# Reordering the expert gather in the MoE phase: row-scale broadcast moved inside the first column group, generator yields after each group, and deferred h2 splits re-anchored

A Trainium2 kernel in Tile, reviewed for correctness before it was run.

## The reference

~~~python
import math
import jax
import jax.numpy as jnp
from jax import lax
import numpy as np
D_MODEL = 2048
BATCH = 1
SEQ = 256
DEPTH = 1
CHUNK = 64
Q_BLOCK = 128
EPS = 1e-6
SB_HEADS = 4
HEAD_DIM = 128
SB_WIDTH = SB_HEADS * HEAD_DIM
FOX_HEADS = 4
FOX_WIDTH = FOX_HEADS * HEAD_DIM
SSM_HEAD_DIM = 64
SSM_HEADS = 16
SSM_INNER = SSM_HEADS * SSM_HEAD_DIM
SSM_GROUPS = 2
SSM_STATE = 128
CONV_WIDTH = 4
SSM_CONV_DIM = SSM_INNER + 2 * SSM_GROUPS * SSM_STATE
N_BRANCH = 3
IN_PROJ_SIZES = (SB_WIDTH, SB_WIDTH, SB_WIDTH,
                 FOX_WIDTH, FOX_WIDTH, FOX_WIDTH, FOX_HEADS,
                 SSM_INNER, SSM_CONV_DIM, SSM_HEADS,
                 N_BRANCH * D_MODEL)
IN_PROJ_WIDTH = sum(IN_PROJ_SIZES)
N_EXPERTS = 16
N_EXPERT_GROUPS = 4
EXPERTS_PER_GROUP = N_EXPERTS // N_EXPERT_GROUPS
TOPK_GROUPS = 1
TOP_K = 2
D_FF_EXPERT = 1024
kernel_name = 'hybrid_sb_fox_ssd_moe_encoder'
def rms_norm(x, gain):
    xf = x.astype(jnp.float32)
    y = xf * lax.rsqrt(jnp.mean(xf * xf, axis=-1, keepdims=True) + EPS)
    return (y * gain.astype(jnp.float32)).astype(x.dtype)
def split_heads(u, n_heads):
    b, s, _ = u.shape
    return u.reshape(b, s, n_heads, -1)
def query_blocks(u):
    b, s = u.shape[:2]
    u = u.reshape((b, s // Q_BLOCK, Q_BLOCK) + u.shape[2:])
    return jnp.moveaxis(u, 1, 0)
def merge_query_blocks(u):
    u = jnp.moveaxis(u, 0, 1)
    return u.reshape((u.shape[0], -1) + u.shape[3:])
def stick_breaking_attention(q, k, v):
    s_len, d = q.shape[1], q.shape[-1]
    scale = d ** -0.5
    k_pos = jnp.arange(s_len)
    def block(args):
        q_blk, blk = args
        q_pos = blk * Q_BLOCK + jnp.arange(Q_BLOCK)
        z = jnp.einsum('bqhd,bkhd->bhqk', q_blk, k).astype(jnp.float32) * scale
        past = k_pos[None, :] < q_pos[:, None]
        log_keep = jnp.where(past, jax.nn.log_sigmoid(-z), 0.0)
        suffix = lax.cumsum(log_keep, axis=3, reverse=True)
        between = jnp.concatenate([suffix[..., 1:], jnp.zeros_like(suffix[..., :1])], axis=-1)
        weight = jnp.where(past, jnp.exp(jax.nn.log_sigmoid(z) + between), 0.0)
        return jnp.einsum('bhqk,bkhd->bqhd', weight.astype(v.dtype), v)
    n_blk = s_len // Q_BLOCK
    out = lax.map(block, (query_blocks(q), jnp.arange(n_blk)))
    return merge_query_blocks(out)
def forgetting_attention(q, k, v, log_f):
    s_len, d = q.shape[1], q.shape[-1]
    scale = d ** -0.5
    k_pos = jnp.arange(s_len)
    f_cum = lax.cumsum(log_f.astype(jnp.float32), axis=1)
    f_key = jnp.swapaxes(f_cum, 1, 2)[:, :, None, :]
    def block(args):
        q_blk, fq_blk, blk = args
        q_pos = blk * Q_BLOCK + jnp.arange(Q_BLOCK)
        logits = (jnp.einsum('bqhd,bkhd->bhqk', q_blk, k).astype(jnp.float32) * scale
                  + jnp.swapaxes(fq_blk, 1, 2)[..., None] - f_key)
        mask = k_pos[None, :] <= q_pos[:, None]
        p = jax.nn.softmax(jnp.where(mask, logits, -jnp.inf), axis=-1)
        return jnp.einsum('bhqk,bkhd->bqhd', p.astype(v.dtype), v)
    n_blk = s_len // Q_BLOCK
    out = lax.map(block, (query_blocks(q), query_blocks(f_cum), jnp.arange(n_blk)))
    return merge_query_blocks(out)
def causal_depthwise_conv(u, w, bias):
    width, ch = w.shape
    out = lax.conv_general_dilated(u, w[:, None, :], window_strides=(1,),
                                   padding=[(width - 1, 0)],
                                   dimension_numbers=('NWC', 'WIO', 'NWC'),
                                   feature_group_count=ch)
    return out + bias
def ssd_chunked(x, dt, a, b_mat, c_mat):
    bsz, s_len, n_h, p = x.shape
    g, n = b_mat.shape[-2:]
    hg = n_h // g
    nc = s_len // CHUNK
    xc = (x * dt[..., None]).reshape(bsz, nc, CHUNK, g, hg, p)
    log_a = (dt * a).reshape(bsz, nc, CHUNK, g, hg)
    bc = b_mat.reshape(bsz, nc, CHUNK, g, n)
    cc = c_mat.reshape(bsz, nc, CHUNK, g, n)
    a_cum = lax.cumsum(log_a, axis=2)
    idx = jnp.arange(CHUNK)
    causal = (idx[:, None] >= idx[None, :])[:, :, None, None]
    seg = a_cum[:, :, :, None] - a_cum[:, :, None, :]
    decay = jnp.exp(jnp.where(causal, seg, -jnp.inf))
    cb = jnp.einsum('bclgn,bcsgn->bclsg', cc, bc)
    y_diag = jnp.einsum('bclsg,bclsgh,bcsghp->bclghp', cb, decay, xc)
    to_end = jnp.exp(a_cum[:, :, -1:] - a_cum)
    states = jnp.einsum('bclgn,bclgh,bclghp->bcghpn', bc, to_end, xc)
    chunk_decay = jnp.exp(a_cum[:, :, -1])
    def step(h, inp):
        st, dec = inp
        return h * dec[..., None, None] + st, h
    h0 = jnp.zeros_like(states[:, 0])
    _, h_in = lax.scan(step, h0, (jnp.moveaxis(states, 1, 0), jnp.moveaxis(chunk_decay, 1, 0)))
    h_in = jnp.moveaxis(h_in, 0, 1)
    y_off = jnp.einsum('bclgn,bcghpn,bclgh->bclghp', cc, h_in, jnp.exp(a_cum))
    return (y_diag + y_off).reshape(bsz, s_len, n_h, p)
def mamba2_mixer(z, xbc, dt_raw, conv_w, conv_b, dt_bias, a_log, d_skip, g_norm):
    b, s, _ = z.shape
    xbc = jax.nn.silu(causal_depthwise_conv(xbc, conv_w, conv_b))
    xs, b_mat, c_mat = jnp.split(xbc, [SSM_INNER, SSM_INNER + SSM_GROUPS * SSM_STATE], axis=-1)
    x_h = xs.reshape(b, s, SSM_HEADS, SSM_HEAD_DIM)
    dt = jax.nn.softplus((dt_raw + dt_bias).astype(jnp.float32))
    a = -jnp.exp(a_log.astype(jnp.float32))
    y = ssd_chunked(x_h, dt, a,
                    b_mat.reshape(b, s, SSM_GROUPS, SSM_STATE),
                    c_mat.reshape(b, s, SSM_GROUPS, SSM_STATE))
    y = y + d_skip.astype(jnp.float32)[:, None] * x_h
    y = y.reshape(b, s, SSM_INNER).astype(z.dtype)
    return rms_norm(y * jax.nn.silu(z), g_norm)
def grouped_moe(h, w_router, b_router, w_gate, w_up, w_down):
    b, s, d = h.shape
    t = h.reshape(b * s, d)
    n_tok = t.shape[0]
    affinity = jax.nn.sigmoid((t @ w_router).astype(jnp.float32))
    sel = (affinity + b_router.astype(jnp.float32)).reshape(n_tok, N_EXPERT_GROUPS, EXPERTS_PER_GROUP)
    group_score = lax.top_k(sel, 2)[0].sum(-1)
    _, g_idx = lax.top_k(group_score, TOPK_GROUPS)
    group_mask = jax.nn.one_hot(g_idx, N_EXPERT_GROUPS, dtype=jnp.float32).sum(1) > 0
    masked = jnp.where(group_mask[:, :, None], sel, -jnp.inf).reshape(n_tok, N_EXPERTS)
    _, e_idx = lax.top_k(masked, TOP_K)
    w_sel = jnp.take_along_axis(affinity, e_idx, axis=-1)
    w_sel = w_sel / jnp.sum(w_sel, axis=-1, keepdims=True)
    combine = jnp.sum(jax.nn.one_hot(e_idx, N_EXPERTS, dtype=jnp.float32) * w_sel[..., None], axis=1)
    combine = combine.astype(t.dtype)
    y = jnp.zeros_like(t)
    for e in range(N_EXPERTS):
        act = jax.nn.silu(t @ w_gate[e]) * (t @ w_up[e])
        y = y + combine[:, e:e + 1] * (act @ w_down[e])
    return y.reshape(b, s, d)
def setup_inputs(seed: int = 0) -> dict:
    key = jax.random.key(seed)
    ks = iter(jax.random.split(key, 40))
    L, D, E, F = DEPTH, D_MODEL, N_EXPERTS, D_FF_EXPERT
    def nrm(shape, scale):
        return jax.random.normal(next(ks), shape, jnp.float32) * scale
    x = nrm((BATCH, SEQ, D), 1.0)
    c = nrm((BATCH, D), 1.0)
    w_ada = nrm((L, D, 6 * D), 0.5 * D ** -0.5)
    b_ada = nrm((L, 6 * D), 0.02)
    g_norm_mix = 1.0 + nrm((L, D), 0.02)
    w_in = nrm((L, D, IN_PROJ_WIDTH), D ** -0.5)
    b_fgate = 3.0 + nrm((L, FOX_HEADS), 0.5)
    g_q_fox = 1.0 + nrm((L, HEAD_DIM), 0.02)
    g_k_fox = 1.0 + nrm((L, HEAD_DIM), 0.02)
    conv_w = nrm((L, CONV_WIDTH, SSM_CONV_DIM), CONV_WIDTH ** -0.5)
    conv_b = nrm((L, SSM_CONV_DIM), 0.02)
    dt0 = jnp.exp(jax.random.uniform(next(ks), (L, SSM_HEADS), jnp.float32,
                                     math.log(1e-3), math.log(1e-1)))
    dt_bias = dt0 + jnp.log(-jnp.expm1(-dt0))
    a_log = jnp.log(jax.random.uniform(next(ks), (L, SSM_HEADS), jnp.float32, 1.0, 16.0))
    d_skip = 1.0 + nrm((L, SSM_HEADS), 0.02)
    g_ssm_norm = 1.0 + nrm((L, SSM_INNER), 0.02)
    w_branch_sb = nrm((L, SB_WIDTH, D), SB_WIDTH ** -0.5)
    w_branch_fox = nrm((L, FOX_WIDTH, D), FOX_WIDTH ** -0.5)
    w_branch_ssm = nrm((L, SSM_INNER, D), SSM_INNER ** -0.5)
    w_out = nrm((L, D, D), D ** -0.5)
    g_norm_ffn = 1.0 + nrm((L, D), 0.02)
    w_router = nrm((D, E), D ** -0.5)
    b_router = nrm((E,), 0.01)
    w_e_gate = nrm((L, E, D, F), D ** -0.5)
    w_e_up = nrm((L, E, D, F), D ** -0.5)
    w_e_down = nrm((L, E, F, D), F ** -0.5)
    return {'x': x, 'c': c, 'w_ada': w_ada, 'b_ada': b_ada, 'g_norm_mix': g_norm_mix,
            'w_in': w_in, 'b_fgate': b_fgate, 'g_q_fox': g_q_fox, 'g_k_fox': g_k_fox,
            'conv_w': conv_w, 'conv_b': conv_b, 'dt_bias': dt_bias, 'a_log': a_log,
            'd_skip': d_skip, 'g_ssm_norm': g_ssm_norm, 'w_branch_sb': w_branch_sb,
            'w_branch_fox': w_branch_fox, 'w_branch_ssm': w_branch_ssm, 'w_out': w_out,
            'g_norm_ffn': g_norm_ffn, 'w_router': w_router, 'b_router': b_router,
            'w_e_gate': w_e_gate, 'w_e_up': w_e_up, 'w_e_down': w_e_down}
def reference(x, c, w_ada, b_ada, g_norm_mix, w_in, b_fgate, g_q_fox, g_k_fox,
              conv_w, conv_b, dt_bias, a_log, d_skip, g_ssm_norm, w_branch_sb,
              w_branch_fox, w_branch_ssm, w_out, g_norm_ffn, w_router, b_router,
              w_e_gate, w_e_up, w_e_down):
    b, s, d = x.shape
    offsets = []
    acc = 0
    for size in IN_PROJ_SIZES[:-1]:
        acc += size
        offsets.append(acc)
    cond = jax.nn.silu(c)
    for layer in range(DEPTH):
        mod = (cond @ w_ada[layer] + b_ada[layer])[:, None, :]
        shift_m, scale_m, gate_m, shift_f, scale_f, gate_f = jnp.split(mod, 6, axis=-1)
        h = rms_norm(x, g_norm_mix[layer]) * (1.0 + scale_m) + shift_m
        (sb_q, sb_k, sb_v, fx_q, fx_k, fx_v, fx_f,
         ssm_z, ssm_xbc, ssm_dt, gate_logits) = jnp.split(h @ w_in[layer], offsets, axis=-1)
        o_sb = stick_breaking_attention(split_heads(sb_q, SB_HEADS), split_heads(sb_k, SB_HEADS),
                                        split_heads(sb_v, SB_HEADS)).reshape(b, s, SB_WIDTH)
        log_f = jax.nn.log_sigmoid((fx_f + b_fgate[layer]).astype(jnp.float32))
        o_fox = forgetting_attention(rms_norm(split_heads(fx_q, FOX_HEADS), g_q_fox[layer]),
                                     rms_norm(split_heads(fx_k, FOX_HEADS), g_k_fox[layer]),
                                     split_heads(fx_v, FOX_HEADS), log_f).reshape(b, s, FOX_WIDTH)
        o_ssm = mamba2_mixer(ssm_z, ssm_xbc, ssm_dt, conv_w[layer], conv_b[layer],
                             dt_bias[layer], a_log[layer], d_skip[layer], g_ssm_norm[layer])
        gates = jax.nn.sigmoid(gate_logits).reshape(b, s, N_BRANCH, d)
        merged = (gates[:, :, 0] * (o_sb @ w_branch_sb[layer])
                  + gates[:, :, 1] * (o_fox @ w_branch_fox[layer])
                  + gates[:, :, 2] * (o_ssm @ w_branch_ssm[layer]))
        x = x + gate_m * (merged @ w_out[layer])
        h = rms_norm(x, g_norm_ffn[layer]) * (1.0 + scale_f) + shift_f
        x = x + gate_f * grouped_moe(h, w_router, b_router, w_e_gate[layer],
                                     w_e_up[layer], w_e_down[layer])
    return x
_drawn_inputs = setup_inputs
def setup_inputs(seed=0):
    import zlib
    import numpy as np
    out = dict(_drawn_inputs(seed))
    spreads = {}
    factors = {'g_norm_mix': 6.998,
     'b_fgate': 3.609,
     'g_q_fox': 8.0,
     'g_k_fox': 8.0,
     'conv_b': 27.495,
     'd_skip': 200.0,
     'g_ssm_norm': 33.844,
     'g_norm_ffn': 6.646,
     'b_router': 6.77}
    for name, (base, spread) in spreads.items():
        noise = np.random.default_rng([zlib.crc32(name.encode()), seed]).standard_normal(out[name].shape)
        drawn = base * np.exp(spread * noise) if base else spread * noise
        out[name] = jnp.asarray(drawn.astype(out[name].dtype))
    for name, factor in factors.items():
        out[name] = (out[name] * factor).astype(out[name].dtype)
    return out
~~~

## The kernel before

This version passed the check below.

Parts that the change does not touch are left out, as marked.

~~~python
import math
from contextlib import ExitStack, contextmanager, nullcontext
import concourse.bass as bass
import concourse.tile as tile
from concourse import mybir
from concourse.masks import make_identity
from concourse._compat import with_exitstack
F32 = mybir.dt.float32
F32R = mybir.dt.float32r
BF16 = mybir.dt.bfloat16
U32 = mybir.dt.uint32
I32 = mybir.dt.int32
AF = mybir.ActivationFunctionType
ALU = mybir.AluOpType
AX = mybir.AxisListType
PSUM = bass.MemoryType.PSUM
DRAM = bass.MemoryType.DRAM
P = 128
D = 2048
KD = D // P
S = 256
NT = S // P
EPS = 1e-6
NH = 4
SSM_H = 16
SSM_I = 1024
CONV = 1536
NE = 16
FF = 1024
CAP = 64
C_SBQ, C_SBK, C_SBV = 0, 512, 1024
C_FXQ, C_FXK, C_FXV, C_FXF = 1536, 2048, 2560, 3072
C_Z, C_XBC, C_DT, C_GATE = 3076, 4100, 5636, 5652
SCALE = 128 ** -0.5
NEG = -1.0e30
ADA1 = 1.1
ADA2 = 0.85
NAT = 3
ROT2 = 12
GR = ((0, 4), (4, 8), (8, 16))
MODN = (2, 2, 4, 4, 4)
MODR = (1.0, 1.2)
NRAWC = 1
NRAW2 = 3
NM = 4
NRAWB = 1
NRAW = 6
# ... lines 48 to 54 left out
):
# ... lines 56 to 62 left out
    def open_pool(**kw):
        st = ctx.enter_context(ExitStack())
        return st, st.enter_context(tc.tile_pool(**kw))
    const = ctx.enter_context(tc.tile_pool(name="const", bufs=1, side="left"))
    wraw = ctx.enter_context(tc.tile_pool(name="wraw", bufs=NRAW, side="left"))
    wspl = ctx.enter_context(tc.tile_pool(name="wspl", bufs=3, side="left"))
# ... lines 69 to 71 left out
    ident = const.tile([P, P], F32)
    make_identity(nc, ident)
    ones = const.tile([P, P], F32)
    dve.memset(ones, 1.0)
    def tri(name, op, on, scale=1, width=P, dt=F32, pl=None, bufs=None):
        t = (pl or ui).tile([P, width], dt, name=name, bufs=bufs)
# ... lines 78 to 84 left out
    nones = ui.tile([P, P], F32)
    dve.memset(nones, -1.0)
    ogt = ui.tile([P, 2 * P], F32)
    dve.memset(ogt[:, 0:P], 1.0)
    dve.tensor_copy(ogt[:, P:2 * P], gt)
    negm = ui.tile([P, P], F32)
# ... lines 91 to 93 left out
    R_GS, R_CB, R_CW, R_GQ, R_GK = 32, 40, 52, 100, 101
    crow = pre.tile([KD, P], F32)
    sp.dma_start(out=crow, in_=c[0].rearrange("(k p) -> k p", p=P))
    rows = pre.tile([P, 2, P], F32)
# ... lines 98 to 106 left out
    colt = ui.tile([P, 2, P], F32)
    cols = colt[:, 0, :]
    def bcast_row(name, src, n):
        t = const.tile([P, n], F32, name=name)
        pool.dma_start(out=t, in_=src.rearrange("(o n) -> o n", o=1).to_broadcast([P, n]))
        return t
    fb_b = bcast_row("fb_b", b_fgate[0], NH)
# ... lines 114 to 117 left out
    iota = const.tile([P, 2 * CAP], F32)
    pool.iota(iota.rearrange("p (a s) -> p a s", s=CAP), pattern=[[0, 2], [1, CAP]], base=1,
              channel_multiplier=0, allow_small_or_imprecise_dtypes=True)
    ecnt = const.tile([P, NE], F32)
    pool.iota(ecnt, pattern=[[-1, NE]], base=NE, channel_multiplier=0,
              allow_small_or_imprecise_dtypes=True)
    id2 = const.tile([P, P], F32)
    for i in range(2):
        dve.tensor_tensor(id2[:, i * CAP:(i + 1) * CAP], ident[:, 0:CAP], ident[:, CAP:P], op=ALU.add)
    modT = const.tile([P, 2, KD], F32)
    badT = colt[:, 1, 0:2 * KD].rearrange("p (v k) -> p v k", k=KD)
    g1T = colt[:, 1, 2 * KD:3 * KD]
    cs = const.tile([P, KD], F32)
    scl_m = const.tile([P, KD], F32)
    dram = ctx.enter_context(tc.tile_pool(name="dram", bufs=1, space=DRAM))
    sumd = dram.tile([4, D], F32)
    rowd = dram.tile([4, D], F32)
    lately = [None] * 3
    @contextmanager
    def behind_lately():
        with tc.issue_after(lately[0].ins), tc.issue_after(lately[1].ins), tc.issue_after(lately[2].ins):
            yield
    def split_w(raw, n=1024):
        ws = wspl.tile([P, 2, 1024], F32R, name="ws")
        h, l = ws[:, 0, :], ws[:, 1, :]
        lately[0] = act.copy(h[:, 0:n], raw)
        lately[1] = dve.tensor_tensor(l[:, 0:n], raw, h[:, 0:n].bitcast(F32), op=ALU.subtract)
        return h, l
    def split_to(h, l, src):
        act.copy(h, src)
        dve.tensor_tensor(l, src, h.bitcast(F32), op=ALU.subtract)
    def rsqrt(p, name, ms, n):
        v = p.tile([P, n], F32, name=name + "_v")
        rsqrt.first = dve.tensor_scalar(v, ms, EPS, None, op0=ALU.add)
        r = p.tile([P, n], F32, name=name + "_r")
        rsqrt.root = act.activation(r, v, AF.Sqrt)
        dve.reciprocal(r, r)
        u = p.tile([P, n], F32, name=name + "_u")
# ... lines 156 to 161 left out
    RAWNAME = {wspl: "ws"}
# ... lines 163 to 170 left out
    def raw_tile(pl=None):
# ... lines 172 to 174 left out
        t = pl.tile([P, 2048], F32, name=RAWNAME.get(pl, "wr"))
# ... lines 176 to 186 left out
    def mx():
        pl = mx_pools[nmx[0] % len(mx_pools)]
        nmx[0] += 1
        t = pl.tile([P, 512], F32, name="mx")
# ... lines 191 to 199 left out
    def ada_cols(c0, cn, acc, pl, behind):
        step = 1024 // cn
        nb, b0 = cn // P, c0 // P
        for k0 in range(0, KD, step):
            t = raw_tile(pl)
            w = t.rearrange("p (k v n) -> p k v n", v=2, n=cn)
            for v in range(2):
                sp.dma_start(out=w[:, :, v, :], in_=w_ada_v[:, k0:k0 + step, v * D + c0:v * D + c0 + cn])
            yield
            for j in range(step):
                k = k0 + j
                after = behind.get(k)
                with tc.issue_after(after.ins) if after else nullcontext():
                    if k == 0:
                        dve.tensor_scalar(acc, w[:, j], cs[:, k:k + 1], None, op0=ALU.mult)
# ... lines 215 to 218 left out
        for i in range(0, 2 * nb, 4):
            ps = mx()
            for j, (v, b) in enumerate(blocks[i:i + 4]):
                pe.matmul(ps[:, j * P:(j + 1) * P], lhsT=acc[:, v, b * P:(b + 1) * P], rhs=ones, start=True,
                          stop=True)
            m, bad = (modT[:, :, b0:b0 + nb], badT[:, :, b0:b0 + nb]) if nb <= 2 else \
# ... lines 225 to 230 left out
    def ada_rest():
        for v in (2, 4, 3, 5):
            for q in range(2):
                ac = ad.tile([P, 1024], F32, name="acc_r", bufs=2)
                for k0 in range(0, KD, 2):
                    w = load_w(w_ada_v, k0, 2, v * D + q * 1024, 1024)
                    yield
                    for j in range(2):
                        k = k0 + j
# ... lines 240 to 244 left out
                for i in range(2):
                    red = ad.tile([P, 512], F32, name="red")
# ... lines 247 to 250 left out
            mr = ad.tile([KD, 3, P], F32, name="red")
# ... lines 252 to 261 left out
    def ada_need(*vs):
        while not ada_have.issuperset(vs):
            next(ada_step.gen, 0)
    class Every:
        def __init__(self, gen):
            self.gen, self.t = gen, 0.0
        def __call__(self, n):
            self.t += n
            while self.t >= 1 and next(self.gen, 0) != 0:
                self.t -= 1
    ada_step = Every(ada_rest())
    def mm_tok(ps, xH, xL, kx, wH, wL, first, last, ts=range(NT)):
        for t in ts:
            o = ps[t] if isinstance(ps, list) else ps[:, t, :]
            a, b = xH[:, kx, t * P:(t + 1) * P], xL[:, kx, t * P:(t + 1) * P]
            pe.matmul(o, lhsT=a, rhs=wH, start=first, stop=False)
            pe.matmul(o, lhsT=a, rhs=wL, start=False, stop=False)
            lately[2] = pe.matmul(o, lhsT=b, rhs=wH, start=False, stop=last)
    def mm_ch(ps, nb, xH, xL, kx, wH, wL, first, last):
        for b in range(nb):
            o = ps[:, b, :]
            a, l = wH[:, b * P:(b + 1) * P], wL[:, b * P:(b + 1) * P]
            pe.matmul(o, lhsT=a, rhs=xH[:, kx, :], start=first and b % 2 == 0, stop=False,
                      skip_group_check=True)
            pe.matmul(o, lhsT=a, rhs=xL[:, kx, :], start=False, stop=False, skip_group_check=True)
            pe.matmul(o, lhsT=l, rhs=xH[:, kx, :], start=False, stop=last, skip_group_check=True)
    def as_mode(ps, mode):
        return ps if mode == "tok" else ps.rearrange("p t (b s) -> p (t b) s", s=S)
# ... lines 290 to 311 left out
    def dn_tile(pl):
        t = pl.tile([P, 2, 512], F32, name="dn")
        return t
    def project(view, ks, c0, mode, xH, xL, ada):
        pv = as_mode(dn_tile(dn_pool), mode)
        for k0 in range(ks[0], ks[1], 4):
            nk = min(4, ks[1] - k0)
            raw = load_w(view, k0, nk, c0, 512)
            mm_part(pv, mode, raw, k0, nk, xH, xL, ks[0], ks[1] - 1)
            ada()
        return pv
    hH = h_pool.tile([P, KD, S], F32R)
    hL = h_pool.tile([P, KD, S], F32R)
# ... lines 325 to 327 left out
    U = ui.tile([P, 12, S + 4], F32)
    z = ui.tile([P, NT, SSM_I], F32)
    pool.memset(U[:, :, 0:4], 0.0)
    fqT = fi.tile([P, NH, S], F32)
    fkT = fi.tile([P, NH, S], F32)
    fv = fi.tile([P, NT, 512], F32)
    qT = si.tile([P, NH, S], F32)
    kT = si.tile([P, NH, S], F32)
    v = si.tile([P, NT, 512], F32)
# ... lines 337 to 340 left out
    yT = pre.tile([P, KD, S], F32)
    def evac(dst, pv, g):
        if g == 0:
            act.copy(dst, pv)
        else:
            dve.tensor_tensor(dst, pv, dst, op=ALU.add)
    def modulation():
        k0 = 0
        for n in MODN:
            acc = pre.tile([P, 2, n * P], F32, name="acc", bufs=2)
            yield from ada_cols(k0 * P, n * P, acc, araw if k0 else None,
                                {0: rx_first, 3: dg_last} if k0 == 0 else {})
            dve.scalar_tensor_tensor(scl_m[:, k0:k0 + n], modT[:, 1, k0:k0 + n], 1.0,
# ... lines 354 to 360 left out
    xt = [araw.tile([P, D], F32, name="wr") for _ in range(NT)]
    for t in range(NT):
        sp.dma_start(out=xt[t], in_=x_v[:, t, :])
    msx = pre.tile([P, NT], F32)
    with tc.issue_after(silu.ins):
        for t in range(NT):
            act.activation(yT[:, 8 * t:8 * t + 8, :].rearrange("p k s -> p (k s)"), xt[t],
                           AF.Square, scale=D ** -0.5, accum_out=msx[:, t:t + 1])
    rx = rsqrt(pre, "rx", msx, NT)
    rx_first = rsqrt.first
    dg = U[:, 11, 4:S + 4].rearrange("p (t s) -> p t s", s=P)
    for t in range(NT):
        dg_last = dve.tensor_scalar(dg[:, t, :], ident, rx[:, t:t + 1], None, op0=ALU.mult)
    for k2 in range(KD // 2):
        ps = mx()
        for j in range(2):
            for t in range(NT):
                pe.matmul(ps[:, j * S + t * P:j * S + (t + 1) * P],
                          lhsT=xt[t][:, (2 * k2 + j) * P:(2 * k2 + j + 1) * P], rhs=dg[:, t, :],
                          start=True, stop=True)
        act.copy(yT[:, 2 * k2:2 * k2 + 2, :], ps.rearrange("p (k s) -> p k s", s=S))
    made = [0]
    mods = modulation()
    def first_set(g):
# ... lines 385 to 387 left out
        while k0 < kb:
            while made[0] <= k0:
                next(mods, 0)
            n = min(4, min(made[0], kb) - k0)
            for pv, (c0, m, _) in zip(tiles, set_sb):
# ... lines 393 to 406 left out
    NG = len(GR)
    for g in range(NG - 1):
        first_set(g)
        for st in (set_fx, set_xbc, set_z):
            other_set(g, st, lambda: mod_step(MODR[g]))
    first_set(NG - 1)
    cols_prep(0)
# ... lines 414 to 420 left out
    def out_tiles(n, k):
        op, out_pool = open_pool(name="out" + n, bufs=1, side="right")
        outps.append(op)
        oH[n] = out_pool.tile([P, k, S], F32R, name="oH" + n)
        oL[n] = out_pool.tile([P, k, S], F32R, name="oL" + n)
    out_tiles("sb", 4)
    sbp, sb = open_pool(name="sbp", bufs=1, side="right")
    Z = sb.tile([P, NH, 384], F32)
    sp_ = sb.tile([P, NH, 384], F32)
    ls = sb.tile([P, NH, 384], F32)
# ... lines 431 to 464 left out
    sip.close()
    other_set(NG - 1, set_fx, lambda: ada_step(ADA1))
    out_tiles("fx", 4)
    fxp, fx = open_pool(name="fxp", bufs=1, side="right")
# ... lines 469 to 479 left out
    smT = fx.tile([P, S], F32)
    act.copy(smT, ps_sm[:, 0:S])
    ps = mx()
    for t in range(NT):
        pe.transpose(ps[:, t * P:(t + 1) * P], smT[:, t * P:(t + 1) * P], ident)
    pst = ps[:, 0:S].rearrange("p (t n) -> p t n", n=P)
    sm = ui.tile([P, NT, 20], F32)
    smx = ui.tile([P, NT, 20], F32)
    smt = ui.tile([P, NT, 20], F32)
    smu = ui.tile([P, NT, 20], F32)
    dve.tensor_tensor(smx[:, :, 0:4], pst[:, :, 0:4],
                      fb_b.rearrange("p (o n) -> p o n", o=1).to_broadcast([P, NT, 4]), op=ALU.add)
    dve.tensor_scalar(smx[:, :, 0:4], smx[:, :, 0:4], -1.0, None, op0=ALU.mult)
    dve.tensor_tensor(smx[:, :, 4:20], pst[:, :, 4:20],
                      dtb_b.rearrange("p (o n) -> p o n", o=1).to_broadcast([P, NT, SSM_H]), op=ALU.add)
    sm_abs = act.activation(smt, smx, AF.Abs)
    act.activation(smt, smt, AF.Exp, scale=-1.0)
# ... lines 497 to 505 left out
    lf = ui.tile([P, NT, NH], F32)
    dve.tensor_scalar(lf, sm[:, :, 0:4], -1.0, None, op0=ALU.mult)
    dt_ = sm[:, :, 4:20]
    la = ui.tile([P, NT, SSM_H], F32)
    with tc.issue_after(sm_abs.ins):
        act.activation(alog_b, alog_b, AF.Exp)
    dve.scalar_tensor_tensor(la, dt_, -1.0,
                             alog_b.rearrange("p (o n) -> p o n", o=1).to_broadcast([P, NT, SSM_H]),
                             op0=ALU.mult, op1=ALU.mult)
    sq = fx.tile([P, NH, S], F32)
    gqs = const.tile([P, 1], F32)
    dve.tensor_scalar(gqs, cols[:, R_GQ:R_GQ + 1], SCALE, None, op0=ALU.mult)
    msq = fx.tile([P, 16], F32)
    for i, src in enumerate((fqT, fkT)):
        act.activation(sq, src, AF.Square, scale=P ** -0.5)
        for h2 in range(2):
            msp = mx()
            for j in range(4):
                pe.matmul(msp[:, j * P:(j + 1) * P],
                          lhsT=sq[:, 2 * h2 + j // 2, j % 2 * P:(j % 2 + 1) * P], rhs=ones, start=True,
                          stop=True)
            dve.tensor_copy(msq[:, i * 8 + h2 * 4:i * 8 + h2 * 4 + 4],
                            msp.rearrange("p (j s) -> p j s", s=P)[:, :, 0])
    rq = rsqrt(fx, "rq", msq, 16)
    for i, (src, g) in enumerate(((fqT, gqs), (fkT, cols[:, R_GK:R_GK + 1]))):
        for h2 in range(2):
            ps = mx()
            for j in range(4):
                n = i * 8 + h2 * 4 + j
                pe.matmul(ps[:, j * P:(j + 1) * P], lhsT=rq[:, n:n + 1].to_broadcast([P, P]), rhs=ident,
                          start=True, stop=True)
            sv = src[:, 2 * h2:2 * h2 + 2, :].rearrange("p h s -> p (h s)")
            dve.scalar_tensor_tensor(sv, sv, g, ps, op0=ALU.mult, op1=ALU.mult)
    pT = fx.tile([P, NH, 384], F32)
    fst = fx.tile([P, NH, NT, 3], F32)
    rg0 = fx.tile([P, NH, P], F32)
    rg1 = fx.tile([P, NH, S], F32)
# ... lines 543 to 545 left out
    for h in range(NH):
        pr = fx.tile([P, 384], F32, name="pr", bufs=2)
# ... lines 548 to 553 left out
        pe.matmul(ps[:, P:384], lhsT=le, rhs=rg1[:, h, :], start=False, stop=False)
        pe.matmul(ps[:, P:S], lhsT=ones, rhs=rg0[:, h, :], start=False, stop=False)
        pe.matmul(ps[:, S:384], lhsT=ident, rhs=negm, start=False, stop=True)
        for t, (a, b) in enumerate(((0, P), (P, 384))):
            m = fst[:, h, t, 0:1]
            dve.tensor_reduce(m, ps[:, a:b], axis=AX.X, op=ALU.max, negate=True)
            act.activation(pr[:, a:b], ps[:, a:b], AF.Exp, bias=m, accum_out=fst[:, h, t, 1:2])
            dve.reciprocal(fst[:, h, t, 2:3], fst[:, h, t, 1:2])
            dve.tensor_scalar(pr[:, a:b], pr[:, a:b], fst[:, h, t, 2:3], None, op0=ALU.mult)
        ps2 = mx()
        for a in range(3):
            pe.transpose(ps2[:, a * P:(a + 1) * P], pr[:, a * P:(a + 1) * P], ident)
        act.copy(pT[:, h, :], ps2[:, 0:384])
    weighted_values("fx", pT, fv)
    fxp.close()
    fip.close()
    other_set(NG - 1, set_xbc, lambda: ada_step(ADA1))
    out_tiles("ss", 8)
    smp, ss = open_pool(name="smp", bufs=1, side="right")
    for b in range(12):
        o = ss.tile([P, S], F32, name="cv", bufs=2)
# ... lines 575 to 581 left out
    xs = ss.tile([P, NT, SSM_I], F32)
    xdt = ss.tile([P, NT, SSM_I], F32)
    for t in range(NT):
        for b4 in range(2):
# ... lines 586 to 590 left out
            for dst, by in ((xdt, dt_[:, t, hl]), (xs, dsk_b[:, hl])):
                dve.tensor_tensor(dst[:, t, cl].rearrange("p (h q) -> p h q", q=64),
                                  ps.rearrange("p (h q) -> p h q", q=64),
                                  by.rearrange("p (h o) -> p h o", o=1).to_broadcast([P, 8, 64]), op=ALU.mult)
    cbm = ss.tile([P, 2, 384], F32)
    for g in range(2):
# ... lines 597 to 599 left out
        pe.matmul(ps[:, S:384], lhsT=Bt[:, P:S], rhs=Ct[:, P:S], start=True, stop=True)
        act.copy(cbm[:, g, :], ps[:, 0:384])
    for c0 in (0, S):
        pool.affine_select(out=cbm[:, :, c0:c0 + P], in_=cbm[:, :, c0:c0 + P],
                           pattern=[[0, 2], [1, P]], compare_op=ALU.is_ge, fill=0.0, base=0,
                           channel_multiplier=-1)
    other_set(NG - 1, set_z, lambda: ada_step(ADA1))
    act.activation(z, z, AF.Silu)
    for h8 in range(2):
        yp = [mx() for _ in range(NT)]
        for hh in range(8):
            h = h8 * 8 + hh
            R = ss.tile([P, 384], F32, name="R", bufs=2)
# ... lines 613 to 615 left out
            pe.matmul(ps[:, 0:S], lhsT=gt, rhs=R[:, 0:S], start=True, stop=False)
            pe.matmul(ps[:, P:S], lhsT=ones, rhs=R[:, S:384], start=False, stop=True)
            pe.matmul(ps[:, S:384], lhsT=gt, rhs=R[:, S:384], start=True, stop=True)
            M = ss.tile([P, 384], F32, name="M", bufs=3)
# ... lines 620 to 630 left out
    msy = ss.tile([P, NT], F32)
# ... lines 632 to 655 left out
    def m_tile(shape, dt):
        t = mt_pool.tile(shape, dt, name="m")
# ... lines 658 to 661 left out
    for n in range(4):
        merged = mg.tile([P, NT, 512], F32)
        for i, (name, wb, kb) in enumerate(branches):
            ps = proj(C_GATE + i * D + n * 512, "tok", lambda: ada_step(ADA2))
            sg = mg.tile([P, NT, 512], F32, name="sg")
            act.activation(sg, ps, AF.Sigmoid)
            ps = project(wb[0].rearrange("(k p) n -> p k n", p=P), (0, kb), n * 512, "tok",
                         oH[name], oL[name], lambda: ada_step(ADA2))
            if i == 0:
                dve.tensor_tensor(merged, ps, sg, op=ALU.mult)
# ... lines 672 to 699 left out
    x2 = x2_pool.tile([P, NT, D], F32)
    h2p, h2_pool = open_pool(name="h2p", bufs=1, side="right")
    h2 = [h2_pool.tile([P, NT, D], BF16, name=f"h2{i}") for i in range(3)]
    fnp, fn = open_pool(name="fnp", bufs=2, side="right")
    r2 = constb.tile([P, NT], F32, name="r2c")
    ident_b = constb.tile([P, P], BF16)
    pool.tensor_copy(ident_b, ident)
    shT = constb.tile([P, KD], F32)
    def row_bcast(dst, v, c0, c1):
        pool.dma_start(out=dst, in_=rowd[v:v + 1, c0:c1].to_broadcast([P, c1 - c0]))
    pool.dma_start(out=shT.rearrange("p (k j) -> p k j", j=2), in_=rowd[1].rearrange("(k p j) -> p k j", p=P, j=2))
    shsc = fn.tile([P, 2, KD], F32, bufs=1)
    wr = fn.tile([P, KD, NE], F32, bufs=1)
    act.dma_start(out=wr, in_=w_router.rearrange("(k p) e -> p k e", p=P))
    def router_prep():
        mr = fn.tile([KD, 2, P], F32, name="prep", bufs=1)
# ... lines 716 to 721 left out
        dve.tensor_tensor(wrA, wr,
                          shsc[:, 1, :].rearrange("p (k o) -> p k o", o=1).to_broadcast([P, KD, NE]),
                          op=ALU.mult)
        ps = mx()
# ... lines 726 to 728 left out
        col = fn.tile([NE, P], F32, name="prep", bufs=1)
        dve.tensor_copy(col, ps[0:NE, 0:1].to_broadcast([NE, P]))
        ps = mx()
        pe.transpose(ps[:, 0:NE], col, ident[0:NE, 0:NE])
        dve.tensor_copy(shr, ps[:, 0:NE])
    wrA = fn.tile([P, KD, NE], F32, bufs=1)
    shr = fn.tile([P, NE], F32, bufs=1)
# ... lines 736 to 744 left out
    mss = fn.tile([P, NT, 4], F32, bufs=1)
    le_b = tri("le_b", ALU.is_ge, 1.0, width=2 * P, dt=BF16, pl=fn, bufs=1)
    warm = fn.tile([P, 1], F32, bufs=1)
    dve.memset(warm, 1.0)
    lgp = mx()
    for n in range(4):
        c0, c1 = n * 512, (n + 1) * 512
        gch = fn.tile([P, 2, 512], F32, bufs=1)
# ... lines 753 to 775 left out
        if n == 0:
            with behind_lately():
                router_prep()
        if n == 3:
            act.activation(warm, warm, AF.Sqrt)
        def h2_first(t):
            vc = fn.tile([P, 512], F32, name="vc", bufs=2)
            dve.tensor_tensor(vc, x2[:, t, c0:c1], gch[:, 1, :], op=ALU.mult)
            act.copy(h2[0][:, t, c0:c1], vc)
            return vc
        def h2_rest(t, vc):
            dve.tensor_tensor(vc, vc, h2[0][:, t, c0:c1], op=ALU.subtract)
            act.copy(h2[1][:, t, c0:c1], vc)
            dve.tensor_tensor(h2[2][:, t, c0:c1], vc, h2[1][:, t, c0:c1], op=ALU.subtract)
        if n == 3:
            late_parts = []
        for t in range(NT):
            x2T = fn.tile([P, 4, P], F32, bufs=1)
            xc = x2[:, t, c0:c1]
            tmp = fn.tile([P, 512], F32, name="tmp", bufs=2)
# ... lines 796 to 800 left out
            act.activation(tmp, xc, AF.Square, scale=D ** -0.5, accum_out=mss[:, t, n:n + 1])
            cp = dve.tensor_copy if n == 3 and t == 1 else act.copy
            cp(x2T, pst.rearrange("p (k s) -> p k s", s=P))
            for b in range(4):
# ... lines 805 to 813 left out
    ms2 = fn.tile([P, NT], F32)
    dve.tensor_reduce(ms2, mss, axis=AX.X, op=ALU.add)
    dve.tensor_copy(r2, rsqrt(fn, "r2", ms2, NT))
    with tc.issue_after(rsqrt.root.ins):
        act.activation(warm, warm, AF.Sigmoid)
    def b3(a, n):
        return a.rearrange("p (o n) -> p o n", o=1).to_broadcast([P, NT, n])
    def small(name, *shape, dt=F32, pl=fn):
        t = pl.tile([P] + list(shape), dt, name=name, bufs=1)
        return t
    lgs = fn.tile([NE, S], F32, name="tmp", bufs=2)
# ... lines 825 to 830 left out
    for t in range(NT):
        dve.scalar_tensor_tensor(aff[:, t, :], lg[:, t, :], r2[:, t:t + 1], shr, op0=ALU.mult,
                                 op1=ALU.add)
    sigm = act.activation(aff, aff, AF.Sigmoid)
    sel = small("sel", NT, NE)
    dve.tensor_tensor(sel, aff, b3(brt_b, NE), op=ALU.add)
# ... lines 837 to 848 left out
    dve.tensor_reduce(m4[:, :, 0], gs, axis=AX.X, op=ALU.max)
    per_t(lambda t: dve.scalar_tensor_tensor(o4[:, t, :], gs[:, t, :], m4[:, t, 0:1], ecnt[:, 0:4],
                                             op0=ALU.is_equal, op1=ALU.mult))
    dve.tensor_reduce(m4[:, :, 1], o4, axis=AX.X, op=ALU.max)
    per_t(lambda t: dve.tensor_scalar(o4[:, t, :], o4[:, t, :], m4[:, t, 1:2], NEG, op0=ALU.is_lt,
                                      op1=ALU.mult))
    sel4 = sel.rearrange("p t (g i) -> p (t g) i", i=4)
    dve.tensor_tensor(sel4, sel4,
                      o4.rearrange("p t (g o) -> p (t g) o", o=1).to_broadcast([P, NT * 4, 4]),
                      op=ALU.add)
    m8, sc, sd = small("m8", NT, 8), small("sc", NT, NE), small("sd", NT, NE)
    asg = small("asg", NT, NE, dt=BF16)
    per_t(lambda t: dve.max(out=m8[:, t, :], in_=sel[:, t, :]))
    per_t(lambda t: dve.tensor_scalar(sc[:, t, :], sel[:, t, :], m8[:, t, 1:2], 2.0 * NE, op0=ALU.is_gt,
                                      op1=ALU.mult))
    per_t(lambda t: dve.scalar_tensor_tensor(sd[:, t, :], sel[:, t, :], m8[:, t, 1:2], ecnt,
                                             op0=ALU.is_ge, op1=ALU.mult))
    dve.tensor_tensor(sc, sc, sd, op=ALU.add)
    per_t(lambda t: dve.max(out=m8[:, t, :], in_=sc[:, t, :]))
    chosen = per_t(lambda t: dve.tensor_scalar(asg[:, t, :], sc[:, t, :], m8[:, t, 1:2], None,
                                               op0=ALU.is_ge))
    rkp = mx()
    rk = rkp[:, 0:NT * NE].rearrange("p (t e) -> p t e", e=NE)
    le = le_b[:, 0:P]
    pe.matmul(rk[:, 0, :], lhsT=le, rhs=asg[:, 0, :], start=True, stop=True)
    pe.matmul(rk[:, 1, :], lhsT=le, rhs=asg[:, 1, :], start=True, stop=False)
    pe.matmul(rk[:, 1, :], lhsT=le_b[:, P:2 * P], rhs=asg[:, 0, :], start=False, stop=True)
    rank = small("rank", NT, NE, pl=constb)
    dve.tensor_tensor(rank, rk, asg, op=ALU.mult)
    def one_hot(rke):
        O = constb.tile([P, NT, 2 * CAP], BF16, name="O")
        dve.tensor_tensor(O, iota.rearrange("p (o s) -> p o s", o=1).to_broadcast([P, NT, 2 * CAP]),
                          rke.to_broadcast([P, NT, 2 * CAP]), op=ALU.is_equal)
        return O
    def slot_scale(rke):
        Or = constb.tile([P, NT, CAP], F32, name="Or")
        for t in range(NT):
            slot_scale.last = dve.tensor_scalar(Or[:, t, :], iota[:, 0:CAP], rke[:, t, :], r2[:, t:t + 1],
                                                op0=ALU.is_equal, op1=ALU.mult)
        return Or
    O0, Or0 = one_hot(rank[:, :, 0:1]), slot_scale(rank[:, :, 0:1])
    cmb = small("cmb", NT, NE, pl=constb)
    dve.tensor_tensor(cmb, asg, aff, op=ALU.mult)
    wsum = small("wsum", NT)
    dve.tensor_reduce(wsum, cmb, axis=AX.X, op=ALU.add)
    dve.reciprocal(wsum, wsum)
    dve.tensor_tensor(cmb, cmb, wsum.rearrange("p (t o) -> p t o", o=1).to_broadcast([P, NT, NE]),
                      op=ALU.mult)
    cnp = mx()
    for t in range(NT):
        pe.matmul(cnp[:, 0:NE], lhsT=le_b[:, P:2 * P], rhs=asg[:, t, :], start=t == 0, stop=t == NT - 1)
    cn = small("cn", NE)
    xr_f = small("xr_f", NE + 1)
    dve.tensor_copy(cn, cnp[:, 0:NE])
    dve.tensor_scalar(xr_f[:, 0:NE], cn, float(CAP), None, op0=ALU.is_gt)
    for q in (2, 3):
        dve.scalar_tensor_tensor(xr_f[:, 0:NE], cn, float(q * CAP), xr_f[:, 0:NE], op0=ALU.is_gt,
                                 op1=ALU.add)
    dve.tensor_reduce(xr_f[:, NE:NE + 1], xr_f[:, 0:NE], axis=AX.X, op=ALU.max)
    xr_i = small("xr_i", NE + 1, dt=I32, pl=constb)
    dve.tensor_copy(xr_i, xr_f)
    fnp.close()
    mxbp.close()
    dn.close()
    ringp, ring_pool = open_pool(name="ring", bufs=3, space=PSUM)
    def mx2():
        t = mx_pool.tile([P, 512], F32, name="mx")
        return t
    moep, moe = open_pool(name="moep", bufs=2, side="right")
    def ring():
        t = ring_pool.tile([P, 2, 512], F32, name="ring")
        return t
    def gather(O, Or, X, kg=8):
        ps = mx2()
        for t in range(NT):
            pe.matmul(ps[:, 0:CAP], lhsT=ones, rhs=Or[:, t, :], start=t == 0, stop=t == NT - 1)
        rB = moe.tile([P, 1, CAP], F32, name="rB", bufs=1)
        act.copy(rB[:, 0, :], ps[:, 0:CAP])
        for g in range(KD // kg):
            yield
            ps = mx2()
            for kk in range(kg):
                k2, j = divmod(g * kg + kk, 2)
                o = ps[:, kk * CAP:(kk + 1) * CAP]
                i = 0
                for t in range(NT):
                    for part in h2:
                        pe.matmul(o, lhsT=part[:, t, k2 * 256 + j:(k2 + 1) * 256:2], rhs=O[:, t, 0:CAP],
                                  start=i == 0, stop=i == 5)
                        i += 1
            ks = slice(g * kg, (g + 1) * kg)
            dve.tensor_tensor(X[:, ks, :], ps[:, 0:kg * CAP].rearrange("p (k s) -> p k s", s=CAP),
                              rB.to_broadcast([P, kg, CAP]), op=ALU.mult)
            dve.tensor_tensor(X[:, ks, :], X[:, ks, :],
                              shT[:, ks].rearrange("p (k o) -> p k o", o=1).to_broadcast([P, kg, CAP]),
                              op=ALU.add)
    def x_tile():
        X = moe.tile([P, KD, CAP], F32, name="X", bufs=2)
        return X
    def scatter(O):
        ps = mx2()
        for t in range(NT):
            pe.matmul(ps[:, t * P:(t + 1) * P], lhsT=O[:, t, :], rhs=ident_b, start=True, stop=True)
        OT = moe.tile([P, S], F32R, name="OT", bufs=3)
        act.copy(OT, ps[:, 0:S])
        return OT
    soon, todo = [], []
    def between():
        for jobs in (soon, todo):
            if jobs:
                return jobs.pop(0)()
    def pair(acc, cc, lhs, k, rhs, last):
        for j in range(2):
            pe.matmul(acc[j * CAP:(j + 1) * CAP, cc, :], lhsT=lhs[:, k + j, :], rhs=rhs[j],
                      start=k == 0, stop=k == last)
    def drain():
        while soon:
            between()
    def unit(lhs, view, nk2):
        acc = ring()
        for k2 in range(nk2):
            raw = load_e(view(k2))
            for cc in range(2):
                pair(acc, cc, lhs, 2 * k2, [raw[:, j * 1024 + cc * 512:j * 1024 + (cc + 1) * 512]
                                            for j in range(2)], 2 * nk2 - 2)
            between()
        return acc
    def hidden(acc):
        raw = moe.tile([P, 1024], F32, name="graw", bufs=1)
        act.copy(raw, acc.rearrange("p a b -> p (a b)"))
        def rest():
            ps = mx2()
            for b in range(8):
                pe.matmul(ps[:, b * CAP:(b + 1) * CAP], lhsT=raw[:, b * P:(b + 1) * P], rhs=id2[:, 0:CAP],
                          start=True, stop=True)
            return ps.rearrange("p (k s) -> p k s", s=CAP)
        return rest
    def gate_unit(wg, X):
        rest = hidden(unit(X, lambda k2: wg[:, k2], 8))
        sg = moe.tile([P, 8, CAP], F32, name="sgt", bufs=1)
        soon.insert(0, lambda: act.activation(sg, rest(), AF.Silu))
        return sg
    def up_unit(wu, X, sg):
        rest = hidden(unit(X, lambda k2: wu[:, k2], 8))
        A = moe.tile([P, 8, CAP], F32, name="A", bufs=1)
        soon.insert(0, lambda: dve.tensor_tensor(A, rest(), sg, op=ALU.mult))
        return A
    def flush():
        while soon or todo:
            between()
    def down_unit(wd, A):
        ys = []
        for hf in range(2):
            acc = unit(A, lambda k2: wd[:, k2, :, hf * 1024:(hf + 1) * 1024], 4)
            y = moe.tile([P, 1024], F32, name="graw", bufs=1)
            dve.tensor_tensor(y, acc.rearrange("p a b -> p (a b)"), late[0][:, hf * 1024:(hf + 1) * 1024],
                              op=ALU.mult)
            yp = late[1].tile([P, 2, 1024], F32R, name="y", bufs=2)
            split_to(yp[:, 0, :], yp[:, 1, :], y)
            ys.append(yp)
        return ys
    def combine_part(OT, cme, parts, n, t):
        cl = slice(n * 512, (n + 1) * 512)
        ps = mx2()
        for i, y in enumerate(parts):
            pe.matmul(ps, lhsT=OT[:, t * P:(t + 1) * P], rhs=y, start=i == 0, stop=i == len(parts) - 1)
        dve.scalar_tensor_tensor(x2[:, t, cl], ps, cme[:, t, :], x2[:, t, cl], op0=ALU.mult, op1=ALU.add)
    def combine(OT, cme, ys):
        for n in range(4):
            parts = [ys[n // 2][:, i, n % 2 * 512:(n % 2 + 1) * 512] for i in range(2)]
            for t in range(NT):
                todo.append(lambda n=n, t=t, parts=parts: combine_part(OT, cme, parts, n, t))
    state = {}
    def prepare(e, kg=8):
        rke = rank[:, :, e:e + 1]
        X = x_tile()
        state[e] = [X, None]
        O, Or = (one_hot(rke), slot_scale(rke)) if e else (O0, Or0)
        parts = gather(O, Or, X, kg)
        def weights():
            state[e][1] = scatter(O)
        return [lambda: next(parts, 0)] * (KD // kg + 1) + [weights]
    jobs = prepare(0, 4)
    for job in jobs[0:3]:
        job()
    with tc.issue_after(slot_scale.last.ins), tc.issue_after(sigm.ins):
        for t in range(NT):
            h2_rest(t, late_parts[t])
    soon += [jobs[3], jobs[4], jobs[5]]
    sg = gate_unit(wg_v[0], state[0][0])
    for e in range(NE - 1):
        soon += prepare(e + 1)
        A = up_unit(wu_v[e], state[e][0], sg)
        if e == 0:
            rotate([pl for pl in rot[0] if pl is not wraw2])
            wr2p.close()
            latep, lt = open_pool(name="latep", bufs=1, side="left")
            late.append(lt.tile([P, D], F32, name="gfB"))
            late.append(lt)
            row_bcast(late[0], 3, 0, D)
        sg = gate_unit(wg_v[e + 1], state[e + 1][0])
        assert len(soon) == 1
        combine(state[e][1], cmb[:, :, e:e + 1], down_unit(wd_v[e], A))
    A, OT = up_unit(wu_v[NE - 1], state[NE - 1][0], sg), state[NE - 1][1]
    while todo:
        todo.pop(0)()
    flush()
    OT, cme = OT.bitcast(F32), cmb[:, :, NE - 1:NE]
    y_last = late[1].tile([P, D], F32, name="y", bufs=2)
    wl_v = w_e_down[0, NE - 1].rearrange("(b p) n -> p b n", p=P)
    def give_out(n):
        cl = slice(n * 512, (n + 1) * 512)
        for t in range(NT):
            combine_part(OT, cme, [y_last[:, cl]], n, t)
            act.dma_start(out=out_v[:, t, cl], in_=x2[:, t, cl])
    for n in range(4):
        cl = slice(n * 512, (n + 1) * 512)
        acc = ring()
        for b0 in (0, 4):
            raw = load_e(wl_v[:, b0:b0 + 4, cl], 4)
            for b in (0, 2):
                pair(acc, 0, A, b0 + b, [raw[:, (b + j) * 512:(b + j + 1) * 512] for j in range(2)], 6)
            if n and b0 == 0:
                give_out(n - 1)
        dve.tensor_tensor(y_last[:, cl], acc[:, 0, :], late[0][:, cl], op=ALU.mult)
    give_out(3)
    with tc.If(nc.values_load(xr_i[0:1, NE:NE + 1], min_val=0, max_val=3) > 0):
        with tc.For_i(0, NE) as ev:
            nr = nc.values_load(xr_i[0:1, bass.ds(ev, 1)], min_val=0, max_val=3)
            rke = moe.tile([P, NT, 1], F32, bufs=1)
            cme = moe.tile([P, NT, 1], F32, bufs=1)
            dve.tensor_copy(rke, rank[:, :, bass.ds(ev, 1)])
            dve.tensor_copy(cme, cmb[:, :, bass.ds(ev, 1)])
            with tc.For_i(0, nr):
                dve.tensor_scalar(rke, rke, -float(CAP), None, op0=ALU.add)
                O, X = one_hot(rke), x_tile()
                OT = scatter(O)
                list(gather(O, slot_scale(rke), X))
                sg = gate_unit(wg_v[bass.ds(ev, 1)][0], X)
                flush()
                A = up_unit(wu_v[bass.ds(ev, 1)][0], X, sg)
# ... lines 1090 to 1093 left out
_INS = ["x", "c", "w_ada", "b_ada", "g_norm_mix", "w_in", "b_fgate", "g_q_fox", "g_k_fox", "conv_w",
# ... lines 1095 to 1097 left out
def kernel(**inputs):
# ... lines 1099 to 1104 left out
    for name in _INS:
        a = _np.ascontiguousarray(inputs[name])
        arrays[f"in_{name}_dram"] = a
        args.append(nc.dram_tensor(f"in_{name}_dram", a.shape, mybir.dt.from_np(a.dtype),
                                   kind="ExternalInput").ap())
    args.append(nc.dram_tensor("out_0_dram", (1, S, D), F32, kind="ExternalOutput").ap())
    with _tile.TileContext(nc) as tc:
        kernel_body(tc, *args)
    r = _run(nc, [arrays], core_ids=[0])
    return r.results[0]["out_0_dram"]
~~~

## The change

The gather for an expert now starts its selection matmuls immediately, and computes the broadcast row scale `rB` after the first group's matmuls, so TensorE need not wait for `slot_scale`. Each `next` yields after one complete column group, which removes one job per expert. For expert 0, the deferred splitting of the last h2 columns is queued behind the first group's final Vector instruction, so the first part of `X` is ready sooner.

~~~diff
--- before.py
+++ after.py
@@ -918,15 +918,9 @@
     def ring():
         t = ring_pool.tile([P, 2, 512], F32, name="ring")
         return t
     def gather(O, Or, X, kg=8):
-        ps = mx2()
-        for t in range(NT):
-            pe.matmul(ps[:, 0:CAP], lhsT=ones, rhs=Or[:, t, :], start=t == 0, stop=t == NT - 1)
-        rB = moe.tile([P, 1, CAP], F32, name="rB", bufs=1)
-        act.copy(rB[:, 0, :], ps[:, 0:CAP])
         for g in range(KD // kg):
-            yield
             ps = mx2()
             for kk in range(kg):
                 k2, j = divmod(g * kg + kk, 2)
                 o = ps[:, kk * CAP:(kk + 1) * CAP]
@@ -935,14 +929,21 @@
                     for part in h2:
                         pe.matmul(o, lhsT=part[:, t, k2 * 256 + j:(k2 + 1) * 256:2], rhs=O[:, t, 0:CAP],
                                   start=i == 0, stop=i == 5)
                         i += 1
+            if g == 0:
+                pr = mx2()
+                for t in range(NT):
+                    pe.matmul(pr[:, 0:CAP], lhsT=ones, rhs=Or[:, t, :], start=t == 0, stop=t == NT - 1)
+                rB = moe.tile([P, 1, CAP], F32, name="rB", bufs=1)
+                act.copy(rB[:, 0, :], pr[:, 0:CAP])
             ks = slice(g * kg, (g + 1) * kg)
             dve.tensor_tensor(X[:, ks, :], ps[:, 0:kg * CAP].rearrange("p (k s) -> p k s", s=CAP),
                               rB.to_broadcast([P, kg, CAP]), op=ALU.mult)
-            dve.tensor_tensor(X[:, ks, :], X[:, ks, :],
-                              shT[:, ks].rearrange("p (k o) -> p k o", o=1).to_broadcast([P, kg, CAP]),
-                              op=ALU.add)
+            gather.last = dve.tensor_tensor(
+                X[:, ks, :], X[:, ks, :],
+                shT[:, ks].rearrange("p (k o) -> p k o", o=1).to_broadcast([P, kg, CAP]), op=ALU.add)
+            yield
     def x_tile():
         X = moe.tile([P, KD, CAP], F32, name="X", bufs=2)
         return X
     def scatter(O):
@@ -1026,16 +1027,17 @@
         O, Or = (one_hot(rke), slot_scale(rke)) if e else (O0, Or0)
         parts = gather(O, Or, X, kg)
         def weights():
             state[e][1] = scatter(O)
-        return [lambda: next(parts, 0)] * (KD // kg + 1) + [weights]
+        return [lambda: next(parts, 0)] * (KD // kg) + [weights]
     jobs = prepare(0, 4)
-    for job in jobs[0:3]:
-        job()
-    with tc.issue_after(slot_scale.last.ins), tc.issue_after(sigm.ins):
+    jobs[0]()
+    first = gather.last
+    jobs[1]()
+    with tc.issue_after(first.ins), tc.issue_after(sigm.ins):
         for t in range(NT):
             h2_rest(t, late_parts[t])
-    soon += [jobs[3], jobs[4], jobs[5]]
+    soon += jobs[2:]
     sg = gate_unit(wg_v[0], state[0][0])
     for e in range(NE - 1):
         soon += prepare(e + 1)
         A = up_unit(wu_v[e], state[e][0], sg)
~~~

## The check

The check is the build for the chip, then a run in the instruction-level simulator with its race detector on. The run must end, and the outputs must be finite and agree with the reference within bounds. The ways it can end:

A. it passes
B. a data race: two accesses to the same memory (SBUF, PSUM or DRAM) that nothing orders, a PSUM bank conflict among them
C. a semaphore race: a wait that different increments can meet, or an increment or clear that is not ordered with a wait and can change what the wait sees
D. deadlock or hang: instructions wait on each other for ever, whether the build finds the cycle, the simulator stops, or the run times out
E. NaN or inf turns up in an output or on the way
F. wrong values: finite, but they differ from the reference by more than the check allows
G. a read of memory that was never written or still holds another tile's data, or an access out of bounds
H. the build refuses the kernel: no space, an operand or instruction that the hardware rules do not allow, or a check of the builder such as low-precision accumulation
I. the chip stops the program with an error

## The review, before the run

**Generator trips.** With `kg=4` there are four groups, and `prepare` returns four `next` jobs plus `weights`. `jobs[0]` runs group 0 with `rB`, and `jobs[1]` runs group 1. `soon += jobs[2:]` then holds groups 2 and 3 and `weights`, the same work as before. With `kg=8` there are two `next` jobs plus `weights`. Nothing follows the last `yield`, so stopping there loses no work. `list(gather(...))` in the overflow loop runs every group.

**Late columns.** Group g reads h2 columns 512g to 512g+511. The deferred parts cover n = 3, columns 1536 to 2047, which only group 3 reads. `h2_rest` is traced before `jobs[3]`, so this read follows the write.

**X inside the first gate unit.** The pair at k2=0 needs k=0,1. Group 2 (k 8–11) is traced after that pair, and group 3 (k 12–15) after k2=1. Their first uses are k2=4 and k2=6. Safe.

**Queue counts.** For e≥1, `up_unit` makes eight `between()` calls, now three `soon` jobs and five `todo`. `gate_unit` takes the A multiply and the other three `todo` jobs. It then inserts one Silu job, so `assert len(soon) == 1` holds. For e=0, `up_unit` pops Silu, two groups and `weights`, again within eight. All eight combine jobs finish before the next `down_unit` rewrites `y`.

**PSUM slots.** `ps` and `pr` are now live together, because the multiply that frees `ps` needs `rB`, which needs `pr`. One slot would be a cycle. `ring` takes 3 × 2 banks, and the Trainium skill's PSUM page gives eight banks per partition, so at most two remain for `mx_pool`. Earlier, `yp = [mx() for _ in range(NT)]` stays live while further `mx()` tiles are used. With tiles alternating between pools, that points to two slots in `mx_pool`, although its `bufs` line is not shown. Two suffice: `pr` is freed by `act.copy`, and both tiles are consumed inside one job.

**Accumulation.** `pr` has its own bank. Each column block of `ps` closes with `i == 5` before the next opens, as before. The arithmetic is unchanged.

**rB.** It has one buffer, is written once per gather and is read by all later groups. The next gather's write waits for those reads. The Python local survives the yields.

**issue_after.** `gather.last` is set inside the generator, and `first` is taken after `jobs[0]`, so it is group 0's add. Group 0 reads none of the late columns, so no data cycle arises through h2.

**Least trusted place.** `h2_rest` reads and writes `vc`, allocated by `fn.tile(... name="vc", bufs=2)`, after `fnp.close()`. The `moe` pool opens on the same side over that space. Previously `h2_rest` waited only for `slot_scale.last` and `sigm`, neither of which needs a `moe` tile. Now its Vector work waits for `first`, which needs `X` and `rB` from `moe`. If either must wait for `vc` to be released, the chain closes: X waits for vc's release, the release for `h2_rest`, and `h2_rest` for group 0's add. The build would report a deadlock.

By address the chain looks open. `X` is the first tag in `moe` (2 × 4 KiB), then `rB` (256 B), `OT` (3 KiB), `graw` (4 KiB), `sgt` and `A` (2 KiB each), about 19.5 KiB. `vc` comes late in `fn`, after `gch`, `x2T` and `tmp`, with only small router tiles behind it. Counted from either end, it falls across `graw`, `sgt` or `A`, whose writes come later. Hidden `fn` tiles could shift this. A wait on the whole closed pool, rather than on overlapping slots, would make the cycle certain. That is the main remaining risk.

Chances: A 0.54, B 0.02, C 0.01, D 0.36, E 0.01, F 0.02, G 0.02, H 0.02, I 0.00.
Forecast: A

## The result

The version deadlocked.

~~~text
DeadlockException: Deadlock detected!
Tile wr_6823 (needed by I-6824, InstDMACopy from kernel.py::742) is waiting for a slot of tag 'wr' (without tag= or offset=, a tile's tag is its name) of pool 'wraw' (bufs=6); all of that tag's slots are held by wr_6570, wr_6581, wr_6587, wr_6593, wr_6599, wr_6605.
Tile wr_6863 (needed by I-6864, InstDMACopy from kernel.py::742) is waiting for a slot of tag 'wr' (without tag= or offset=, a tile's tag is its name) of pool 'wrawb' (bufs=1); all of that tag's slots are held by wr_6621.
Tile O_6615 (needed by I-6616, InstTensorTensor from kernel.py::880) is waiting for a slot of tag 'O' (without tag= or offset=, a tile's tag is its name) of pool 'constb' (bufs=1); all of that tag's slots are held by O_6405.
Tile mx_6470 (needed by I-6471, InstMatmult from kernel.py::930) is waiting for a slot of tag 'mx' (without tag= or offset=, a tile's tag is its name) of pool 'mxp' (bufs=2); all of that tag's slots are held by mx_6438, mx_6463.
Tile Or_6935 (needed by I-6936, InstTensorScalarPtr from kernel.py::886) is waiting for a slot of tag 'Or' (without tag= or offset=, a tile's tag is its name) of pool 'constb' (bufs=1); all of that tag's slots are held by Or_6617.
Tile wr_6879 (needed by I-6880, InstDMACopy from kernel.py::742) is waiting for a slot of tag 'wr' (without tag= or offset=, a tile's tag is its name) of pool 'wrawc' (bufs=1); all of that tag's slots are held by wr_6637.
Tile m_6885 (needed by I-6886, InstDMACopy from kernel.py::742) is waiting for a slot of tag 'm' (without tag= or offset=, a tile's tag is its name) of pool 'mtp' (bufs=4); all of that tag's slots are held by m_6756, m_6767, m_6801, m_6817.
Tile ws_6903 (needed by I-6904, InstDMACopy from kernel.py::742) is waiting for a slot of tag 'ws' (without tag= or offset=, a tile's tag is its name) of pool 'wspl' (bufs=3); all of that tag's slots are held by ws_6773, ws_6779, ws_6785.
If the tiles on a line above must be live at the same time, raise bufs= for their tag or give some of them another tag.
  line 1113, in kernel: with _tile.TileContext(nc) as tc:
~~~

## The repair

A later version passed the same check. Against the failing version:

~~~diff
--- before.py
+++ after.py
@@ -933,19 +933,19 @@
             if g == 0:
                 pr = mx2()
                 for t in range(NT):
                     pe.matmul(pr[:, 0:CAP], lhsT=ones, rhs=Or[:, t, :], start=t == 0, stop=t == NT - 1)
                 rB = moe.tile([P, 1, CAP], F32, name="rB", bufs=1)
                 act.copy(rB[:, 0, :], pr[:, 0:CAP])
             ks = slice(g * kg, (g + 1) * kg)
             dve.tensor_tensor(X[:, ks, :], ps[:, 0:kg * CAP].rearrange("p (k s) -> p k s", s=CAP),
                               rB.to_broadcast([P, kg, CAP]), op=ALU.mult)
-            gather.last = dve.tensor_tensor(
+            dve.tensor_tensor(
                 X[:, ks, :], X[:, ks, :],
                 shT[:, ks].rearrange("p (k o) -> p k o", o=1).to_broadcast([P, kg, CAP]), op=ALU.add)
             yield
     def x_tile():
         X = moe.tile([P, KD, CAP], F32, name="X", bufs=2)
         return X
     def scatter(O):
         ps = mx2()
         for t in range(NT):
@@ -1025,23 +1025,22 @@
         X = x_tile()
         state[e] = [X, None]
         O, Or = (one_hot(rke), slot_scale(rke)) if e else (O0, Or0)
         parts = gather(O, Or, X, kg)
         def weights():
             state[e][1] = scatter(O)
         return [lambda: next(parts, 0)] * (KD // kg) + [weights]
     jobs = prepare(0, 4)
     jobs[0]()
-    first = gather.last
     jobs[1]()
-    with tc.issue_after(first.ins), tc.issue_after(sigm.ins):
-        for t in range(NT):
-            h2_rest(t, late_parts[t])
+    h2_rest(0, late_parts[0])
+    with tc.issue_after(slot_scale.last.ins), tc.issue_after(sigm.ins):
+        h2_rest(1, late_parts[1])
     soon += jobs[2:]
     sg = gate_unit(wg_v[0], state[0][0])
     for e in range(NE - 1):
         soon += prepare(e + 1)
         A = up_unit(wu_v[e], state[e][0], sg)
         if e == 0:
             rotate([pl for pl in rot[0] if pl is not wraw2])
             wr2p.close()
             latep, lt = open_pool(name="latep", bufs=1, side="left")
~~~

## Which parts matter

Each of these was run through the same check:

- only the part of the repair at lines 1034 to 1038 (from `first = gather.last`) of the failing version: passed the check

## Why

The fault is the new anchor for the deferred splits, `first = gather.last` with `with tc.issue_after(first.ins), tc.issue_after(sigm.ins):`. It puts the Vector work of `h2_rest` behind the last Vector instruction of group 0. That instruction needs tiles of `moe`, a pool opened after `fnp.close()`. `h2_rest` still uses `vc`, a tile of the closed `fn`.

The tile numbers give the place. Group 0 at `kg=4` has 4 × 6 = 24 matmuls. From mx_6438 they run I-6439 to I-6462, and the next number is mx_6463. So mx_6438 is group 0's `ps` and mx_6463 is `pr`. Counting on gives:

- two `pr` matmuls, 6464 and 6465;
- the tile `rB`, 6466, and `act.copy`, 6467;
- the multiply, 6468, and the add, 6469, which is `gather.last`;
- mx_6470, group 1's `ps`, whose first matmul is I-6471 at line 930, as printed.

The message also shows how far the schedule got. Or_6617, made just after O_6615, already holds the only `Or` slot, so expert 0's `Or` had been released and its readers, the `pr` matmuls, were placed. Yet mx_6463 is still held, and its only later reader is `act.copy(rB[:, 0, :], pr[:, 0:CAP])`. That copy had not been placed. Its source was ready, so what it lacked was its destination, `rB` in `moe`.

In code order:

1. `h2_first` writes `vc`; `fn` closes and `moe` opens on the same side.
2. The copy into `rB`, the multiply into `X` and the add (`first`) follow.
3. `h2_rest` follows, the last user of the late `vc` tiles.

The earlier copy waits for space of the closed `fn`, which `vc` still keeps. The release of `vc` waits for the later `h2_rest`. `h2_rest` waits, by the new edge, for the add, and the add waits for the copy through `rB`. The cycle is closed.

The printed lines are consequences. Group 1 cannot get a third `mx` slot. O_6405 stays held because groups 1 to 3 and `scatter` still need it, so O_6615 waits. The weight buffers (`wr`, `ws`, `m`) fit the same picture: the expert units cannot run without `X`. Raising `bufs=` for `mx` would not help: beside `ring` at most two banks remain for `mx_pool`, and `rB` would stay stuck (not run).

The message has no line for `rB` or for the space of `moe`, so the wait on `fn`'s space is inferred. Among the tiles `h2_rest` touches, `vc` is the only one from the closed pool. Whether the wait is for overlapping addresses or for the whole pool is not settled. A coarse dependency of `h2_rest` on group 1's reads of `h2` cannot be what closes the cycle: the repaired version keeps that order, and both `mx` tiles, and passes.

The repair runs `h2_rest(0, late_parts[0])` with no edge and puts `h2_rest(1, …)` behind `slot_scale.last` and `sigm`. Neither anchor needs a `moe` tile: at that point `slot_scale.last` is the write of `Or0` in `constb`, and `sigm` comes before the pool closes. The `vc` tiles can then be released before anything in `moe` is written. The lines from `first = gather.last` on passed alone, so they decide. This is a cure, since the edge that closed the cycle is gone.

Dropping the assignment to `gather.last` is tidying. The new order inside `gather`, with `ps` and `pr` live together, stays and passes. Leaving `h2_rest(0, …)` free of an edge may be tuning. Keeping one block for both and only restoring the old anchors was not run on this version.

## On a chip

The build refuses this version, so no program reaches a chip. If the same orders and waits were emitted, the code suggests a real hang: the Vector queue, which a skill page describes as strict FIFO, would hold the `X` multiply waiting for `rB` ahead of the `h2_rest` work that frees `rB`'s space. No run on a chip is shown.

## The review in hindsight

The review described the right cycle: "X waits for vc's release, the release for `h2_rest`, and `h2_rest` for group 0's add." It then forecast A instead of D.

The step that went wrong is "By address the chain looks open." It laid `moe` out in the order of the `tile()` calls, with `X` first. On the review's own sizes either order keeps `X` and `rB` within the first 8.25 KiB, so this alone does not change its estimate. It assumed that only overlapping addresses matter and that the visible `fn` tiles place `vc` well enough. Which of these two failed is not shown. It said itself that hidden tiles could shift this and that a wait on the whole pool would make the cycle certain, so the suspicion was never closed.

The printed code was enough to distrust the edge. The old anchors, `slot_scale.last` and `sigm`, need nothing from `moe`. The new one is an instruction that reads and writes `moe` tiles, and work on a tile of the closed pool is queued behind it. The finding that two `mx` slots suffice for `ps` and `pr` was sound, as the repair keeps both.

## What to carry to other kernels

When an ordering edge such as `issue_after` is moved to a later instruction, list every tile that this instruction and its producers need, and ask whose release gives them their space. If the delayed work is the last user of a tile in a closed pool, and the anchor needs a tile of a pool opened over that space, treat it as a deadlock until the build shows otherwise. Look for an anchor that, with all its producers, needs nothing from the new pool. In the deadlock message, number the tiles to find the first instruction not placed; the slot lines may show only what piled up behind it.
